# A change to a kernel

A Trainium2 kernel in Tile. Each change is traced through the code before it is run; then its result is given, and at the end why.

## The inputs

From the reference program:

~~~python
D_MODEL = 1024
BATCH = 1
SEQ = 256
DEPTH = 2
D_FF = 2816
EPS = 1e-6
Q_BLOCK = 128
NEG_INF = -1e30
MLA_HEADS = 8
MLA_NOPE_DIM = 64
MLA_ROPE_DIM = 32
MLA_V_DIM = 64
MLA_Q_RANK = 256
MLA_KV_RANK = 128
ROPE_BASE = 10000.0
DIFF_HEADS = 8
DIFF_HEAD_DIM = 32
POOL_WINDOWS = (2, 4, 8, 16)
POOL_GROUP = 128
POOL_WIDTH = POOL_GROUP * len(POOL_WINDOWS)
N_BRANCH = 3
BRANCH_WIDTH = 512
DIFF_QK = DIFF_HEADS * 2 * DIFF_HEAD_DIM
DIFF_V = DIFF_HEADS * 2 * DIFF_HEAD_DIM
GATE_WIDTH = N_BRANCH * D_MODEL
IN_SPLITS = (MLA_Q_RANK, MLA_KV_RANK, MLA_ROPE_DIM, DIFF_QK, DIFF_QK, DIFF_V, POOL_WIDTH, GATE_WIDTH)
IN_WIDTH = sum(IN_SPLITS)
HEAD_DIM = 64
D_PLE = 256
ATTN_Q_HEADS = 8
ATTN_KV_HEADS = 2
ATTN_GROUP = ATTN_Q_HEADS // ATTN_KV_HEADS
WINDOW = 128
ROPE_THETA = 500000.0
ROPE_DIM = HEAD_DIM // 4
MLSTM_HEADS = 4
MLSTM_CHUNK = 64
MLSTM_CONV = 4
GATE_CAP = 15.0
RWKV_HEADS = 4
RWKV_W_RANK = 64
RWKV_A_RANK = 64
RWKV_G_RANK = 128
RWKV_GN_EPS = 64e-5
def setup_inputs(seed=0):
    out = dict(first_inputs(seed))
    for name, value in second_inputs(seed + 1).items():
        if name != "x":
            out[name + "_2"] = value
    return out
def setup_inputs(seed=0):
    import zlib
    import numpy as np
    out = dict(_drawn_inputs(seed))
    spreads = {}
    factors = {'ffn1_norm': 2.886,
     'mla_q_norm': 8.0,
     'mla_kv_norm': 7.595,
     'diff_subln': 3.265,
     'pool_b': 3.71,
     'ffn2_norm': 3.968,
     'attn_sinks_2': 4.088,
     'mlstm_i_bias_2': 64.0,
     'rwkv_k_k_2': 34.408,
     'rwkv_ln_b_2': 8.0,
     'ln_ffn2_post_2': 3.016,
     'ln_ple_pre_2': 4.111}
    for name, (base, spread) in spreads.items():
        noise = np.random.default_rng([zlib.crc32(name.encode()), seed]).standard_normal(out[name].shape)
        drawn = base * np.exp(spread * noise) if base else spread * noise
        out[name] = __import__('jax').numpy.asarray(drawn.astype(out[name].dtype))
    for name, factor in factors.items():
        out[name] = (out[name] * factor).astype(out[name].dtype)
    return out
~~~

## The kernel

This version passes the check below. Parts that the changes do not touch are left out, as marked.

~~~python
import math
from contextlib import ExitStack, contextmanager
import numpy as np
import concourse.bass as bass
from concourse import mybir
F32 = mybir.dt.float32
F32R = mybir.dt.float32r
I32 = mybir.dt.int32
BF16 = mybir.dt.bfloat16
BF16_NP = mybir.dt.np(BF16)
AF = mybir.ActivationFunctionType
ALU = mybir.AluOpType
AX = mybir.AxisListType
PSUM = bass.MemoryType.PSUM
P = 128
T = 256
# ... lines 17 to 50 left out
def _mask_names():
    return [("cz", 256), ("sw", 256), ("lz", 256), ("bd", 128), ("mk4", 512), ("mx1", 128), ("ms", 640), ("rst", 256)]
# ... lines 53 to 58 left out
def layout(inp):
# ... lines 60 to 154 left out
    m["mk4"] = np.concatenate([up * bd, inc * bd, up * bd, inc * bd], axis=1)
    m["mx1"] = ((p[:, None] + 1 == p[None, :]) & (p[:, None] % 2 == 0)).astype(np.float32)
    ms = []
    for z in (2, 4, 8, 16, 32):
        r, q = p[:, None] // z, p[None, :] // z
        ms.append(((r == q + 1) & (q % 2 == 0)).astype(np.float32))
    m["ms"] = np.concatenate(ms, axis=1)
# ... lines 162 to 183 left out
def four(b):
    return b.rearrange("p (a t) -> p a t", a=4)
def bc(x, n):
    return x.unsqueeze(1).to_broadcast([x.shape[0], n, x.shape[1]])
class Net:
    def __init__(s, tc, ctx, A):
        s.tc, s.nc, s.A, s.n, s.tags, s.last, s.hold = tc, tc.nc, A, 0, {}, {}, {}
        nc = s.nc
        ctx.enter_context(s.phase(
# ... lines 193 to 195 left out
            dict(mm=2, st=1)))
# ... lines 197 to 213 left out
    def phase(s, name, sb, ps):
        s.n += 1
        with s.tc.tile_pool(name=f"{name}_{s.n}", bufs=1, reuse_waits="tile") as a, \
# ... lines 217 to 219 left out
            yield
            s.tags = old
    def tile(s, shape, tag, dt=F32):
        s.n += 1
        pool, bufs = s.tags[tag]
        return pool.tile(shape, dt, tag=tag, name=f"{tag}_{s.n}", bufs=bufs)
    def t2(s, tag, dt=F32):
        return s.tile([P, 2, T], tag, dt)
    def ps(s, tag):
        return s.tile([P, 512], tag)
# ... lines 230 to 235 left out
    def m(s, name, lo=0, hi=None):
        o, w = s.moff[name]
        return s.msk[:, o + lo:o + (w if hi is None else hi)]
    def fetch(s, out, ap):
        s.tc.keep_in_program_order(s.nc.sync.dma_start(out=out, in_=ap))
    def weights(s, aps, n=CH, parts=4, tags=("wh", "wl")):
# ... lines 242 to 244 left out
        for i in range(np_):
            for ap, n in zip(aps, ns):
                m = n // np_
                raws.append(s.tile([P, 1024], "raw"))
                s.fetch(raws[-1][:, :m], ap[:, i * m:(i + 1) * m])
        out = [Weight(n // parts) for n in ns]
        for i in range(parts):
            for j, w in enumerate(out):
# ... lines 253 to 256 left out
                w.parts.append((hi, lo))
        return out
    def chain(s, ins):
        i = ins.ins
# ... lines 261 to 265 left out
        return ins
    def behind(s, i, mark):
        s.tc.add_manual_dep(i.ins, mark.name, mybir.DependencyInfo(mybir.DependencyClass.NoSync, mybir.DependencyReason.DATA), reason="behind")
        return i
    def held(s, i):
        m = s.hold.get(i.ins.engine)
        return s.behind(i, m) if m is not None else i
    def mm3(s, out, w, c, n, a, start, stop, pin=lambda i: i):
        w = w.cols(c, n)
        for i, (x, y) in enumerate(((0, 0), (0, 1), (1, 0))):
            pin(s.nc.tensor.matmul(out, lhsT=w[x], rhs=a[:, y], start=start and i == 0,
                                   stop=stop and i == 2, skip_group_check=True))
    def mm2(s, bank, w, c, a, start, stop):
        hi, lo = w.cols(c, P)
        s.nc.tensor.matmul(bank, lhsT=hi, rhs=a.rearrange("p a t -> p (a t)"), start=start, stop=False, skip_group_check=True)
        s.nc.tensor.matmul(bank[:, :T], lhsT=lo, rhs=a[:, 0], start=False, stop=stop, skip_group_check=True)
# ... lines 282 to 289 left out
        def tile(k, w, b):
            for j in range(2):
                s.mm2(b[j], w, k * T + j * P, act[k], k == 0, k == 7)
# ... lines 293 to 304 left out
    def mm3t(s, out, w, c, n, a, h, start, stop):
        w = w.cols(c, n)
        for i, (x, y) in enumerate(((0, 0), (1, 0), (0, 1))):
            s.nc.tensor.matmul(out, lhsT=a[:, y, h * P:h * P + P], rhs=w[x], start=start and i == 0,
                               stop=stop and i == 2, skip_group_check=True)
# ... lines 310 to 312 left out
        def tile(k, w, b):
            width = w.m * len(w.parts) // 8
            for j in range(-(-width // P)):
                m = min(P, width - j * P)
                s.mm3(b[:m, j * T:(j + 1) * T], w, k * width + j * P, m, act[k], k == 0 and j == 0, k == 7)
# ... lines 318 to 338 left out
    def colsum(s, sq):
        b = s.ps("st")
# ... lines 341 to 344 left out
    def spread_ps(s, r, pin=lambda i: i):
        b = s.ps("st")
        for h in range(2):
            pin(s.nc.tensor.transpose(b[:, h * P:(h + 1) * P], r[:, h:h + 1].to_broadcast([P, P]), s.c("ident")))
        return b[:, :T]
    def warm(s, tag, n):
        b = s.ps(tag)
        for _ in range(n):
            s.chain(s.nc.tensor.matmul(b[:, :T].rearrange("p (a t) -> p a t", a=2), lhsT=s.zero, rhs=bc(s.zero, 2), start=True, stop=True))
# ... lines 354 to 402 left out
    def tile(n, k, pin=lambda i: i):
        if n.gain:
            a = n.act[k]
            n.s.split(a[:, 0], a[:, 1], n.s.x[:, k], n.s.v(n.gain, k), pin)
# ... lines 407 to 429 left out
    def tile(n, k, pin=lambda i: i):
        a = n.act[k]
        n.s.split(a[:, 0], a[:, 1], n.s.x[:, k], n.both[:, k:k + 1], pin)
# ... lines 433 to 458 left out
class Post:
# ... lines 460 to 462 left out
        p.held = []
    def total(p, sq, stop=False):
        s = p.s
        if p.sum is None:
            p.sum = s.ps("st")
        for h in range(2):
            s.chain(s.nc.tensor.matmul(p.sum[:, h:h + 1], lhsT=sq[:, h * P:(h + 1) * P], rhs=s.c("ones", 0, 1),
                                       start=p.n == 0 and h == 0, stop=stop, skip_group_check=True))
# ... lines 471 to 476 left out
    def step(p, o, bank, late=False):
        s = p.s
        nc = s.nc
        if o in (6, 7):
            p.sq[o] = s.tile([P, T], "csum")
            s.chain(nc.scalar.activation(p.sq[o], bank[:, o % 2], AF.Square))
            p.held.append((o, bank))
# ... lines 484 to 503 left out
    def finish(p, eps, half, nxt, out=None):
# ... lines 505 to 521 left out
        def mul(k, n):
            y = p.yg[k // 2][:, k % 2:k % 2 + n]
            s.chain(nc.vector.tensor_tensor(y, y, bc(rb, n), op=ALU.mult))
# ... lines 525 to 544 left out
def ffn(s, nrm, wg, wu, wd, evac, ws=None, ahead=None, pre=None, mid=None):
# ... lines 546 to 549 left out
    def down(j, h, last):
        w, = s.weights([wd[j]], tags=("dh", "dl") if last else ("wh", "wl"))
        if last:
            s.hold = {i.engine: i for i in made}
            ready.append(ahead and ahead())
# ... lines 555 to 565 left out
    def note(i):
        if j == NG - 1:
            made.append(i.ins)
# ... lines 569 to 576 left out
    for j in range(NG):
# ... lines 578 to 591 left out
        nc.vector.tensor_tensor(ga, ga, bc(rb, 2), op=ALU.mult)
# ... lines 593 to 609 left out
def ffn_a(s, nrm, l, f, nxt, ws=None, ahead=None, pre=None, mid=None):
    nc, A = s.nc, s.A
    with s.phase("fa", dict(t=2, **FFN_SB), FFN_PS):
        rh = []
        def evac(o, bank):
            if o % 2 == 0:
                return
            if not rh:
                rh.append(s.spread(nrm.r, 0.5))
            t = s.t2("t")
            nc.vector.tensor_tensor(t, bank, bc(rh[0], 2), op=ALU.mult)
# ... lines 621 to 626 left out
def rope_table(s, pos_ap, invf):
    nc = s.nc
    pi_ = s.tile([P, T], "row", I32)
    nc.scalar.dma_start(out=pi_, in_=pos_ap.to_broadcast([P, T]))
# ... lines 631 to 650 left out
def distances(s, pos_ap):
    nc = s.nc
    pk, pq = s.tile([P, T], "row", I32), s.tile([P, 2], "posq", I32)
    nc.scalar.dma_start(out=pk, in_=pos_ap.to_broadcast([P, T]))
# ... lines 655 to 664 left out
    for h, o in ((1, slice(0, 256)), (0, slice(256, 384))):
        ks = slice(0, 256) if h else slice(0, 128)
# ... lines 667 to 673 left out
def softmax_rows(s, sc):
    nc = s.nc
    mx, sm, rs = s.tile([P, 2], "mx"), s.tile([P, 2], "sm"), s.tile([P, 2], "rs")
    nc.vector.tensor_reduce(mx, sc, axis=AX.X, op=ALU.max, negate=True)
# ... lines 678 to 681 left out
def transposed(s, blocks):
    nc = s.nc
    b = s.ps("PT")
    for i, a in enumerate(blocks):
        nc.tensor.transpose(b[:, i * P:(i + 1) * P], a, s.c("ident"))
    t = s.tile([P, len(blocks) * P], "pT")
    nc.scalar.activation(t, b[:, :len(blocks) * P], AF.Copy)
# ... lines 689 to 698 left out
def _mix_a(s, nrm, l, nxt, ws, ahead):
# ... lines 700 to 704 left out
    r2 = bc(rb, 2)
# ... lines 706 to 731 left out
    for c in range(3):
# ... lines 733 to 741 left out
        else:
# ... lines 743 to 746 left out
            qs = s.t2("sc")
            nc.vector.tensor_tensor(qs, two(br), bc(sin, 2), op=ALU.mult)
            nc.vector.tensor_tensor(qr, qr, bc(cos, 2), op=ALU.mult)
            nc.vector.tensor_tensor(qr, qr, qs, op=ALU.add)
# ... lines 751 to 758 left out
    for t in (kT.quad(0), kT.quad(1)):
        nc.scalar.activation(t[64:96], bc(kr, 4), AF.Copy)
# ... lines 761 to 770 left out
    vm, vd = s.tile([P, 2, 512], "cc"), None
# ... lines 772 to 780 left out
    for st in range(4):
        sh = 1 << st
        dst = aa[st % 2]
        nc.vector.tensor_tensor(dst[:, st:, sh:], cur[:, st:, sh:], cur[:, st:, :T - sh], op=ALU.add)
        nc.vector.tensor_copy(dst[:, st:, :sh], cur[:, st:, :sh])
        m = s.tile([P, T], "row")
        nc.vector.scalar_tensor_tensor(m[:, 16:], dst[:, st, 16:], 0.5 / sh, pin[:, st, 16:], op0=ALU.mult, op1=ALU.subtract)
        nc.vector.tensor_tensor(m[:, :16], dst[:, st, :16], s.c("icnt", 16 * st, 16 * st + 16), op=ALU.mult)
        nc.vector.tensor_tensor(m[:, :16], m[:, :16], pin[:, st, :16], op=ALU.subtract)
        s.split(pq[st][:, 0], pq[st][:, 1], m)
# ... lines 791 to 800 left out
                                    op0=ALU.add, op1=ALU.mult)
            s.split(yp[g][:, 0], yp[g][:, 1], y)
    dqk = Wide(s, 8, "cc")
    vd = []
    def proj(j):
        if j < 4:
            b, = s.gemm([A["a_win"][l, j]], act)
            nc.vector.scalar_tensor_tensor(dqk.pair(j), two(b), 32 ** -0.5 if j < 2 else 1.0, r2, op0=ALU.mult, op1=ALU.mult)
        else:
            if not vd:
                vd.append(s.tile([P, 2, 512], "cc"))
            b = s.gemm_t(A["a_win"][l, j], act)
            for h in range(2):
                nc.scalar.activation(vd[0][:, h, (j - 4) * T:(j - 3) * T], b[:, h * T:(h + 1) * T], AF.Copy,
                                     scale=nrm.r[:, h:h + 1])
    th = Wide(s, 24, "th")
    def gate(i):
        b, = s.gemm([A["a_win"][l, 8 + i]], act)
        g = th.pair(i)
        nc.vector.tensor_tensor(g, two(b), r2, op=ALU.mult)
        nc.scalar.activation(g, g, AF.Tanh, scale=0.5)
    def mla(qt):
        nk = P * (qt + 1)
        ob = s.ps("O")
        for pr in range(4):
            b = s.ps("S")
            for e in range(2):
                nc.tensor.matmul(b[:, e * nk:(e + 1) * nk], lhsT=qT[2 * pr + e][:96, qt * P:(qt + 1) * P],
                                 rhs=kT[2 * pr + e][:96, :nk], start=True, stop=True)
            sc = s.tile([P, 2, nk], "sc")
            nc.vector.scalar_tensor_tensor(sc, two(b[:, :2 * nk]), rq[:, qt:qt + 1], bc(s.m("cz", 0 if qt else P, 256), 2),
                                           op0=ALU.mult, op1=ALU.add)
            rs = softmax_rows(s, sc)
            for e in range(2):
                nc.vector.tensor_scalar(sc[:, e], sc[:, e], rs[:, e:e + 1], None, op0=ALU.mult)
            pt = transposed(s, [sc[:, e, j * P:(j + 1) * P] for e in range(2) for j in range(qt + 1)])
            for e in range(2):
                hd = 2 * pr + e
                for j in range(qt + 1):
                    i = e * (qt + 1) + j
                    nc.tensor.matmul(ob[e * 64:e * 64 + 64, pr * P:(pr + 1) * P], lhsT=vm[:, j, hd * 64:hd * 64 + 64],
                                     rhs=pt[:, i * P:(i + 1) * P], start=j == 0, stop=j == qt, skip_group_check=True)
            if pr == 3:
                ts = slice(qt * P, (qt + 1) * P)
                hi, lo = ym.halves(0, 4)
                s.split(hi[:, :, ts], lo[:, :, ts], four(ob))
            yield
    lv = s.v(f"a_lam_{l}", 0, 4)
    lp, le, nlam = (s.tile([P, 2], "lam") for _ in range(3))
    nc.vector.tensor_tensor(lp[:32], lv[:32, 0:2], lv[:32, 2:4], op=ALU.mult)
    lb = s.ps("st")
    nc.tensor.matmul(lb[:, :2], lhsT=s.c("ones")[:32], rhs=lp[:32], start=True, stop=True)
    nc.scalar.activation(le, lb[:, :2], AF.Exp)
    nc.vector.tensor_tensor(nlam[:, 0:1], le[:, 1:2], le[:, 0:1], op=ALU.subtract)
    nc.vector.tensor_scalar(nlam[:, 0:1], nlam[:, 0:1], lam0, None, op0=ALU.subtract)
    nc.vector.tensor_scalar(nlam[:, 1:2], s.v(f"a_sub_{l}"), 1.0 - lam0, None, op0=ALU.mult)
    def diff(qt):
        nk = P * (qt + 1)
        ob = s.ps("O")
        dm = s.dist[:, 0:256] if qt else s.dist[:, 256:384]
        for j in range(4):
            qm = s.tile([P, 4, P], "qm")
            for i in range(4):
                nc.vector.tensor_scalar(qm[:, i], dqk[j][:, qt * P:(qt + 1) * P], s.c("m4", i, i + 1), None, op0=ALU.mult)
            for e in range(2):
                hd = 2 * j + e
                b = s.ps("S")
                for m in range(2):
                    nc.tensor.matmul(b[:, m * nk:(m + 1) * nk], lhsT=qm[:, 2 * e + m], rhs=dqk[4 + j][:, :nk],
                                     start=True, stop=True)
                sc = s.tile([P, 2, nk], "sc")
                nc.vector.scalar_tensor_tensor(sc, bc(dm, 2), -(2.0 ** -(hd + 1)), two(b[:, :2 * nk]), op0=ALU.mult, op1=ALU.add)
                rs = softmax_rows(s, sc)
                nc.vector.tensor_tensor(rs[:, 1:2], rs[:, 1:2], nlam[:, 0:1], op=ALU.mult)
                nc.vector.tensor_scalar(sc[:, 1], sc[:, 1], rs[:, 1:2], None, op0=ALU.mult)
# ... lines 876 to 883 stand in the diff
                    nc.scalar.activation(o, o3, AF.Square)
                    ss = s.tile([P, 8], "o8")
                    nc.vector.tensor_reduce(ss, o, axis=AX.X, op=ALU.add)
                    r, _ = s.rstd(ss, 8, 64, tv="o8", tr="o8")
                    nc.vector.tensor_tensor(o, o3, r.unsqueeze(2).to_broadcast([P, 8, 64]), op=ALU.mult)
                    tb = s.ps("PT")
                    of = o.rearrange("p a d -> p (a d)")
                    for i in range(4):
                        nc.tensor.transpose(tb[:, i * P:(i + 1) * P], of[:, i * P:(i + 1) * P], s.c("ident"))
                    ts = slice(qt * P, (qt + 1) * P)
                    for i in range(2):
                        hi, lo = yd.pair(i)
                        s.split(hi[:, :, ts], lo[:, :, ts], four(tb)[:, 2 * i:2 * i + 2], nlam[:, 1:2])
                yield
    def items():
        yield from mla(1)
        yield from mla(0)
        yield from diff(1)
        yield from diff(0)
    it = items()
    for j in range(6):
        proj(j)
        next(it)
    for i in range(12):
        gate(i)
        for _ in range(2 if i < 6 else 1):
            next(it, None)
    for _ in it:
        pass
    ma = Act(s, 8)
    mg = Wide(s, 8, "qk")
    for n, y in ((2, yp), (0, ym), (1, yd)):
        for hf in range(2):
            w, = s.weights([A["a_wbr"][l, hf * 3 + n]])
            bs = [s.ps("S" if hf else "mm"), s.ps("S" if hf else "mm")]
            for k in range(4):
                for o in range(4):
                    s.mm3(bs[o // 2][:, (o % 2) * T:(o % 2 + 1) * T], w, k * 512 + o * P, P,
                          y[k], k == 0 and o % 2 == 0, k == 3)
            for i in range(2):
                g, m = th.pair(4 * n + 2 * hf + i), mg.pair(2 * hf + i)
                if n == 2:
                    nc.vector.scalar_tensor_tensor(m, g, 1.0, two(bs[i]), op0=ALU.add, op1=ALU.mult)
                else:
                    t = s.t2("sc")
                    nc.vector.scalar_tensor_tensor(t, g, 1.0, two(bs[i]), op0=ALU.add, op1=ALU.mult)
                    nc.vector.tensor_tensor(m, m, t, op=ALU.add)
                if n == 1:
                    s.split(*ma.pair(2 * hf + i), m, 0.5)
    def add(b, ps):
        xs = s.x[:, 2 * b:2 * b + 2]
        nc.vector.tensor_tensor(xs, xs, two(ps), op=ALU.add)
        nxt.step(b)
    b0, b1 = s.gemm([A["a_wout"][l, 0], A["a_wout"][l, 1]], ma)
    add(0, b0)
    add(1, b1)
    ws = [s.weights([A["a_wout"][l, j]]) for j in (2, 3)]
    ready = ahead()
    for j in (2, 3):
        b, = s.gemm(None, ma, ("S",), ws=ws[j - 2])
        add(j, b)
    nxt.finish()
    return ready
def rwkv(s, nrm, l, rb, first, wrk, yh, yl):
    nc, A = s.nc, s.A
    act, r2 = nrm.act, bc(rb, 2)
    U = Wide(s, 8, "ra")
    def shift(j, b):
        u, d = s.t2("ud"), s.t2("ud")
        nc.vector.tensor_tensor(u, two(b), r2, op=ALU.mult)
        nc.vector.tensor_tensor(d[:, :, 1:], u[:, :, :T - 1], u[:, :, 1:], op=ALU.subtract)
        nc.vector.tensor_scalar(d[:, :, 0:1], u[:, :, 0:1], -1.0, None, op0=ALU.mult)
        for i in range(2):
            nc.vector.scalar_tensor_tensor(U[2 * j + i], d[:, i], s.v(f"b_mu_{l}", 2 * j + i), u[:, i], op0=ALU.mult, op1=ALU.add)
    half, omk, gam = s.tile([P, 4], "half"), s.tile([P, 2], "omk"), s.tile([P, 2, 4], "gam")
# ... lines 959 to 964 left out
    nc.scalar.activation(tw[:64], U[6][:64], AF.Tanh)
    nc.scalar.activation(tw[64:], U[6][64:], AF.Copy)
    nc.scalar.activation(sg, U[7], AF.Tanh, scale=0.5)
    nc.vector.tensor_scalar(sg, sg, 1.0, None, op0=ALU.add)
    yield
    bw, ba = s.ps("rw"), s.ps("rw")
# ... lines 971 to 980 left out
    LE = s.tile([P, 2, 2, T], "ra")
    L, E = LE[:, 0], LE[:, 1]
    for j in range(2):
        nc.vector.tensor_tensor_scan(L[:, j], s.m("rst"), lw[:, j], 0.0, op0=ALU.mult, op1=ALU.add)
    nc.scalar.activation(E, L, AF.Exp)
    Ei, Ep = s.t2("el"), s.t2("el")
    nc.scalar.activation(Ei, L, AF.Exp, scale=-1.0)
    ep4, l4, e4 = (x.rearrange("p a (c t) -> p a c t", c=4) for x in (Ep, L, E))
    nc.vector.memset(ep4[:, :, :, 0:1], 1.0)
    for j in range(2):
        nc.scalar.activation(ep4[:, j, :, 1:], l4[:, j, :, :63], AF.Exp)
    nc.vector.tensor_copy(gam.unsqueeze(3), e4[:, :, :, 63:64])
    yield
    shift(1, b1)
    b2, = s.gemm([A["b_win_r"][l, 2]], act)
    k3 = U.pair(1)
    sq, kk = s.t2("el"), s.t2("el")
    for j in range(2):
        kc = s.v(f"b_kk_{l}", j)
        nc.scalar.activation(sq[:, j], U[2 + j], AF.Square, scale=kc)
        nc.vector.tensor_scalar(kk[:, j], U[2 + j], kc, None, op0=ALU.mult)
    bs = s.ps("st")
    for h in range(2):
        for j in range(2):
            nc.tensor.matmul(bs[:, (2 * h + j) * 2:(2 * h + j) * 2 + 2], lhsT=sq[:, j, h * P:(h + 1) * P], rhs=s.c("m2"),
                             start=True, stop=True)
    v8, rn = s.tile([P, 8], "t8"), s.tile([P, 8], "t8")
    nc.vector.tensor_scalar(v8, bs[:, :8], 1e-24, None, op0=ALU.max)
    nc.gpsimd.tensor_tensor(rn, v8, s.mhalf[:, :8], op=ALU.pow)
    yield
    bn = s.ps("rw")
    rx = s.tile([P, 8, 64], "ud")
    nc.vector.tensor_copy(rx, rn.unsqueeze(2).to_broadcast([P, 8, 64]))
    rxf = rx.rearrange("p a d -> p (a d)")
    for j in range(2):
        for h in range(2):
            q = (2 * h + j) * 2
            nc.tensor.transpose(bn[:, j * T + h * P:j * T + (h + 1) * P], rxf[:, q * 64:(q + 2) * 64], s.c("ident"))
    k2 = s.t2("el")
    for j in range(2):
        nc.vector.tensor_scalar(k2[:, j], a[:, j], s.v(f"b_ka_{l}", j), omk[:, j:j + 1], op0=ALU.mult, op1=ALU.add)
    nc.vector.tensor_tensor(k2, k2, k3, op=ALU.mult)
    nc.vector.tensor_tensor(kk, kk, two(bn), op=ALU.mult)
    AR, BK = s.tile([P, 4, 2, P], "rp"), s.tile([P, 2, 2, T], "ra")
    v4 = lambda x: x.rearrange("p a (h t) -> p (a h) t", h=2)
    nc.vector.scalar_tensor_tensor(AR[:, :, 0], v4(kk), -1.0, v4(Ep), op0=ALU.mult, op1=ALU.mult)
    nc.vector.tensor_tensor(kk, kk, a, op=ALU.mult)
    nc.vector.tensor_tensor(BK[:, 0], kk, Ei, op=ALU.mult)
    nc.vector.tensor_tensor(BK[:, 1], k2, Ei, op=ALU.mult)
    BKm = [s.tile([P, 2, 2, T], "ra") for _ in range(2)]
    nc.vector.tensor_scalar(BKm[0], BK, s.c("m2", 0, 1), None, op0=ALU.mult)
    nc.scalar.activation(BKm[1], BK, AF.Copy, scale=s.c("m2", 1, 2))
    shift(0, b0)
    nc.vector.tensor_tensor(AR[:, :, 1], v4(U.pair(0)), v4(E), op=ALU.mult)
    shift(2, b2)
    yield
    bon = s.tile([P, 2, 2, T], "rp")
    for j in range(2):
        nc.vector.scalar_tensor_tensor(bon[:, 0, j], U[j], s.v(f"b_rk_{l}", j), k2[:, j], op0=ALU.mult, op1=ALU.mult)
    bb = s.ps("rw")
    bdf = s.tile([P, P], "bdf")
    nc.vector.tensor_copy(bdf, s.m("bd"))
    nc.tensor.matmul(bb, lhsT=bdf, rhs=bon[:, 0].rearrange("p a t -> p (a t)"), start=True, stop=True)
    nc.vector.tensor_tensor(bon[:, 0], two(bb), U.pair(2), op=ALU.mult)
    bg = s.ps("rw")
    for j in range(2):
        nc.tensor.matmul(bg[:, j * T:(j + 1) * T], lhsT=wrk[:, 512 + j * P:512 + (j + 1) * P], rhs=sg, start=True, stop=True)
    nc.scalar.activation(bon[:, 1], two(bg), AF.Copy, scale=0.5)
    for j in range(2):
        nc.scalar.activation(bon[:, 0, j], bon[:, 0, j], AF.Identity, bias=s.v(f"b_lnb_{l}", j))
    yield
    def tok(dst, f):
        b = s.ps("rw")
        for h in range(2):
            for j in range(2):
                nc.tensor.transpose(b[:, (2 * h + j) * P:(2 * h + j + 1) * P], f(j, h), s.c("ident"))
        nc.scalar.activation(dst, two(b), AF.Copy)
# ... lines 1058 to 1081 stand in the diff
            nc.vector.tensor_tensor(X[:, o], un[2 * h + i][:, :, T:T + P], bc(s.m("mx1"), 2), op=ALU.mult)
        o = slice(4 * h, 4 * h + 4)
        nc.vector.tensor_tensor(X[:, o], X[:, o], nb4(s.c("ident")), op=ALU.add)
        b = s.ps("rw")
        for i in range(4):
            nc.tensor.transpose(b[:, i * P:(i + 1) * P], X[:, 4 * h + i], s.c("ident"))
        nc.scalar.activation(T_[:, o], four(b), AF.Copy)
    yield
    tok(At, lambda j, h: AR[:, 2 * j + h, 0])
    tok(Vt, lambda j, h: U[4 + j][:, hs(h)])
    for st in range(5):
        for h in range(2):
            o = slice(4 * h, 4 * h + 4)
# ... lines 1095 to 1110 stand in the diff
                for i in range(4):
                    nc.tensor.transpose(b[:, i * P:(i + 1) * P], X[:, 4 * h + i], s.c("ident"))
                nc.scalar.activation(T_[:, 4 * h:4 * h + 4], four(b), AF.Copy)
        yield
    MV = s.t2("el")
# ... lines 1116 to 1122 stand in the diff
    for u in range(8):
        h, j, e, c = u // 4, (u % 4) // 2, u % 2, u % 4
        nc.tensor.matmul(b[e * 64:e * 64 + 64, (2 * h + j) * P:(2 * h + j + 1) * P], lhsT=At[:, h, c * 64:c * 64 + 64],
                         rhs=X[:, u], start=True, stop=True, skip_group_check=True)
    nc.scalar.activation(TA, four(b), AF.Copy)
    yield
    ub, yb = s.ps("rw"), s.ps("rw")
# ... lines 1130 to 1137 stand in the diff
        mu, ss = s.tile([P, 4], "t8"), s.tile([P, 4], "t8")
        nc.vector.tensor_reduce(mu, y4, axis=AX.X, op=ALU.add)
        nc.vector.tensor_scalar(mu, mu, 1.0 / 64, None, op0=ALU.mult)
        yc, sq = s.tile([P, 4, 64], "el"), s.tile([P, 4, 64], "el")
        nc.vector.tensor_tensor(yc, y4, b4(mu), op=ALU.subtract)
        nc.scalar.activation(sq, yc, AF.Square)
        nc.vector.tensor_reduce(ss, sq, axis=AX.X, op=ALU.add)
        rg, _ = s.rstd(ss, 4, 64, 64e-5, "t8", "t8")
        nc.vector.tensor_tensor(yc, yc, b4(rg), op=ALU.mult)
        yield
        ycf = yc.rearrange("p a d -> p (a d)")
        b = s.ps("rw")
        for j in range(2):
            nc.tensor.transpose(b[:, j * P:(j + 1) * P], ycf[:, j * P:(j + 1) * P], s.c("ident"))
        o = s.tile([P, 2, P], "el")
        for j in range(2):
            nc.vector.scalar_tensor_tensor(o[:, j], b[:, j * P:(j + 1) * P], s.v(f"b_lnw_{l}", j), bon[:, 0, j, hs(h)],
                                           op0=ALU.mult, op1=ALU.add)
        nc.vector.tensor_tensor(o, o, bon[:, 1, :, hs(h)], op=ALU.mult)
        s.split(yh[:, :, hs(h)], yl[:, :, hs(h)], o)
    Us = s.t2("el")
    S = None
    s.mark = {}
    for c in range(4):
        h, rs = c // 2, slice((c % 2) * 64, (c % 2) * 64 + 64)
        if S is not None:
            for j in range(2):
                o = slice(h * T + j * P, h * T + (j + 1) * P)
                ins = nc.tensor.matmul(ub[rs, o], lhsT=TA[:, 2 * h + j, rs], rhs=S[:, j], start=False, stop=True, skip_group_check=True)
            s.mark[f"ub{c}"] = ins.ins
        nc.scalar.activation(Us[rs, h], ub[rs, h * T:(h + 1) * T], AF.Copy)
        if S is not None:
            for j in range(2):
                o = slice(h * T + j * P, h * T + (j + 1) * P)
                nc.tensor.matmul(yb[rs, o], lhsT=AR[:, 2 * j + h, 1, rs], rhs=S[:, j], start=False, stop=False, skip_group_check=True)
        if c < 3:
            sb = s.ps("st")
            for j in range(2):
                o = slice(j * P, (j + 1) * P)
                nc.tensor.matmul(sb[:, o], lhsT=Kt[rs, h, o], rhs=Vt[rs, h, o], start=j == 0, stop=False, skip_group_check=True)
            for j in range(2):
                o = slice(j * P, (j + 1) * P)
                ins = nc.tensor.matmul(sb[:, o], lhsT=Bt[rs, h, o], rhs=Us[rs, h, o], start=False, stop=True, skip_group_check=True)
            s.mark[f"st{c}"] = ins.ins
            S1 = s.tile([P, 2, P], "S_")
            for j in range(2):
                g = gam[:, j, c:c + 1]
                nc.vector.scalar_tensor_tensor(S1[:, j], sb[:, j * P:(j + 1) * P], g, s.m("bd"), op0=ALU.mult, op1=ALU.mult)
                if S is not None:
                    nc.vector.scalar_tensor_tensor(S1[:, j], S[:, j], g, S1[:, j], op0=ALU.mult, op1=ALU.add)
            S = S1
# ... lines 1189 to 1196 stand in the diff
                pass
        yield
    gn = norm(1)
    next(gn)
    yield
    next(gn, None)
def mlstm(s, nrm, l, rb, wif, yh, yl):
    nc, A = s.nc, s.A
    act, r2 = nrm.act, bc(rb, 2)
    b, = s.gemm(None, act, ws=wif)
    gi, gf, one = (s.tile([4, T], "row") for _ in range(3))
    bi = s.tile([P, 2], "t8")
    nc.vector.tensor_scalar(bi[:4, 0:1], s.v(f"b_ib_{l}")[:4], 1.0 / 15, None, op0=ALU.mult)
    nc.vector.tensor_scalar(bi[:4, 1:2], s.v(f"b_fb_{l}")[:4], 1.0 / 15, None, op0=ALU.mult)
    nc.vector.tensor_tensor(gi, b[0:4, :T], rb[0:4], op=ALU.mult)
    nc.vector.tensor_tensor(gf, b[32:36, :T], rb[32:36], op=ALU.mult)
    nc.scalar.activation(gi, gi, AF.Tanh, bias=bi[:4, 0:1], scale=1.0 / 15)
    nc.scalar.activation(gf, gf, AF.Tanh, bias=bi[:4, 1:2], scale=1.0 / 15)
    nc.scalar.activation(gf, gf, AF.Exp, scale=-15.0)
    nc.scalar.activation(gf, gf, AF.Ln, bias=1.0)
    nc.vector.memset(one, 1.0)
    G, M = s.tile([4, T], "row"), s.tile([4, T], "row")
    nc.vector.tensor_tensor_scan(G, one, gf, 0.0, op0=ALU.mult, op1=ALU.subtract)
    nc.vector.scalar_tensor_tensor(gi, gi, 15.0, G, op0=ALU.mult, op1=ALU.subtract)
    nc.vector.tensor_tensor_scan(M, one, gi, NEG, op0=ALU.mult, op1=ALU.max)
    nc.vector.scalar_tensor_tensor(G, G, -1.0, M, op0=ALU.mult, op1=ALU.subtract)
    nc.vector.tensor_scalar(M, M, -1.0, None, op0=ALU.mult)
    yield
    bt = s.ps("PT")
    for i, x in enumerate((gi, G)):
        for h in range(2):
            nc.tensor.transpose(bt[:, (2 * i + h) * 4:(2 * i + h) * 4 + 4], x[:4, h * P:(h + 1) * P], s.c("ident")[:4, :4])
    cm = s.tile([P, 16], "cm")
    nc.scalar.activation(cm[:, 0:8], bt[:, 0:8], AF.Copy)
    nc.scalar.activation(cm[:, 8:16], bt[:, 8:16], AF.Exp)
    qk = s.tile([P, 4, T], "att")
    for c in range(2):
        b, = s.gemm([A["b_win_m"][l, c]], act)
        x, t = s.t2("sc"), s.t2("sc")
        nc.vector.tensor_tensor(x, two(b), r2, op=ALU.mult)
        for i in range(2):
            cv = lambda j: s.v(f"b_cv_{l}", 4 * j + 2 * c + i)
            o = qk[:, 2 * c + i]
            nc.scalar.activation(o, x[:, i], AF.Copy, scale=cv(3))
            for j in range(3):
                d = 3 - j
                nc.vector.scalar_tensor_tensor(o[:, d:], x[:, i, :T - d], cv(j), o[:, d:], op0=ALU.mult, op1=ALU.add)
        o = qk[:, 2 * c:2 * c + 2]
        nc.scalar.activation(t, o, AF.Tanh, scale=0.5)
        nc.vector.scalar_tensor_tensor(o, t, 1.0, o, op0=ALU.add, op1=ALU.mult)
        yield
    qm = s.tile([P, 2, 2, T], "att")
    for e in range(2):
        nc.scalar.activation(qm[:, e], qk[:, 0:2], AF.Copy, scale=s.c("m2", e, e + 1))
    va = s.tile([P, 2, 4, 65], "va")
    b = s.gemm_t(A["b_win_m"][l, 2], act)
    nc.vector.memset(va[:, :, :, 64:65], 1.0)
    for h in range(2):
        nc.scalar.activation(va[:, h, :, 0:64], b[:, h * T:(h + 1) * T].rearrange("p (a d) -> p a d", a=4), AF.Copy,
                             scale=nrm.r[:, h:h + 1])
    yield
    bo, = s.gemm([A["b_win_m"][l, 3]], act)
    so = s.t2("so")
    nc.vector.tensor_tensor(so, two(bo), r2, op=ALU.mult)
    nc.scalar.activation(so, so, AF.Tanh, scale=0.5)
    yield
    nu = s.tile([P, 2, 4, 65], "nu")
    nb = None
    for hd in range(4):
        j, e = hd // 2, hd % 2
        bm = s.ps("PT")
        nc.tensor.matmul(bm[:, :T], lhsT=s.c("ident")[:4, hd:hd + 1].to_broadcast([4, P]), rhs=M[:4], start=True, stop=True)
        wm = s.tile([P, 384], "sc")
        nc.vector.scalar_tensor_tensor(wm[:, :T], s.m("lz"), NEG, bm[:, :T], op0=ALU.mult, op1=ALU.add)
        nc.vector.scalar_tensor_tensor(wm[:, T:], s.m("lz", 0, P), NEG, bm[:, P:T], op0=ALU.mult, op1=ALU.add)
        nc.scalar.activation(wm[:, :T], wm[:, :T], AF.Exp, bias=cm[:, hd:hd + 1])
        nc.scalar.activation(wm[:, T:], wm[:, T:], AF.Exp, bias=cm[:, 4 + hd:5 + hd])
        b = s.ps("S")
        nc.tensor.matmul(b[:, :T], lhsT=qk[:, 2 + j, :P], rhs=qm[:, e, j], start=True, stop=True)
        nc.tensor.matmul(b[:, T:T + P], lhsT=qk[:, 2 + j, P:], rhs=qm[:, e, j, P:], start=True, stop=True)
        nc.vector.scalar_tensor_tensor(wm, b[:, :384], 1.0 / 32, wm, op0=ALU.mult, op1=ALU.mult)
# ... lines 1278 to 1286 stand in the diff
    n8 = nu.rearrange("p h a d -> p (h a) d")
    num = n8[:, :, 0:64]
    de, ss, t8 = s.tile([P, 8], "t8"), s.tile([P, 8], "t8"), s.tile([P, 8], "t8")
    q8 = s.tile([P, 8, 64], "sc")
    nc.scalar.activation(q8, num, AF.Square)
    nc.vector.tensor_reduce(ss, q8, axis=AX.X, op=ALU.add)
    den = n8[:, :, 64:65]
    nc.vector.scalar_tensor_tensor(de.unsqueeze(2), den, -1.0, den, op0=ALU.mult, op1=ALU.max)
    nc.vector.tensor_tensor(de, de, cm[:, 8:16], op=ALU.max)
    nc.vector.reciprocal(de, de)
    nc.vector.tensor_tensor(t8, de, de, op=ALU.mult)
    nc.vector.tensor_tensor(ss, ss, t8, op=ALU.mult)
    rr, _ = s.rstd(ss, 8, 64, EPS, "t8", "t8")
    nc.vector.tensor_tensor(rr, rr, de, op=ALU.mult)
    h8 = s.tile([P, 8, 64], "sc")
    nc.vector.tensor_tensor(h8, num, rr.unsqueeze(2).to_broadcast([P, 8, 64]), op=ALU.mult)
    yield
    nf = h8.rearrange("p a d -> p (a d)")
    b = s.ps("PT")
    for h in range(2):
        for j in range(2):
            nc.tensor.transpose(b[:, (2 * j + h) * P:(2 * j + h + 1) * P], nf[:, (2 * h + j) * P:(2 * h + j + 1) * P], s.c("ident"))
    nc.vector.scalar_tensor_tensor(so, so, 1.0, two(b), op0=ALU.add, op1=ALU.mult)
    hg = s.tile([P, 2], "t8")
    nc.vector.tensor_scalar(hg, s.v(f"b_mn_{l}", 0, 2), 0.5, None, op0=ALU.mult)
    for j in range(2):
        s.split(yh[:, j], yl[:, j], so[:, j], hg[:, j:j + 1])
    yield
def swa(s, nrm, l, rb, yh, yl):
    nc, A = s.nc, s.A
    act, r2 = nrm.act, bc(rb, 2)
    cos, sin = s.cs2
    sk = s.tile([P, 8], "sink")
    s.fetch(sk, A["b_sink"][l].to_broadcast([P, 8]))
    def rope(x, n):
        b = s.ps("PT")
        nc.tensor.matmul(b[:, :n * T], lhsT=s.c("rot2"), rhs=x.rearrange("p a t -> p (a t)"), start=True, stop=True)
        t = s.tile([P, n, T], "sc")
        nc.vector.tensor_tensor(t, b[:, :n * T].rearrange("p (a t) -> p a t", a=n), bc(sin, n), op=ALU.mult)
        nc.vector.tensor_tensor(x, x, bc(cos, n), op=ALU.mult)
        nc.vector.tensor_tensor(x, x, t, op=ALU.add)
    b, = s.gemm([A["b_win_akv"][l]], act)
    kv = s.t2("sc")
    nc.vector.tensor_tensor(kv, two(b), r2, op=ALU.mult)
    bv = s.ps("S")
    for h in range(2):
        nc.tensor.transpose(bv[:, h * P:(h + 1) * P], kv[:, 1, h * P:(h + 1) * P], s.c("ident"))
    vt = s.tile([P, 2, P], "vt")
    nc.scalar.activation(vt, bv[:, :T].rearrange("p (a t) -> p a t", a=2), AF.Copy)
    rope(kv[:, 0:1], 1)
    km = s.t2("km")
    for e in range(2):
        nc.vector.tensor_scalar(km[:, e], kv[:, 0], s.c("m2", e, e + 1), None, op0=ALU.mult)
    yield
    q = s.tile([P, 4, T], "att")
    for c in range(2):
        b, = s.gemm([A["b_win_aq"][l, c]], act)
        nc.vector.scalar_tensor_tensor(q[:, 2 * c:2 * c + 2], two(b), 0.125, r2, op0=ALU.mult, op1=ALU.mult)
        rope(q[:, 2 * c:2 * c + 2], 2)
        yield
    for qt in (1, 0):
        nk = P * (qt + 1)
        ob = s.ps("O")
        for i in range(4):
            b = s.ps("S")
            for e in range(2):
                nc.tensor.matmul(b[:, e * nk:(e + 1) * nk], lhsT=q[:, i, qt * P:(qt + 1) * P], rhs=km[:, e, :nk],
                                 start=True, stop=True)
            sc = s.tile([P, 2, nk], "sc")
            nc.vector.scalar_tensor_tensor(sc, bc(s.m("sw", 0 if qt else P, 256), 2), NEG, two(b[:, :2 * nk]),
                                           op0=ALU.mult, op1=ALU.add)
            mx, sm, es, rs = (s.tile([P, 2], "t8") for _ in range(4))
            sk2 = sk[:, 2 * i:2 * i + 2]
            nc.vector.tensor_reduce(mx, sc, axis=AX.X, op=ALU.max)
            nc.vector.tensor_tensor(mx, mx, sk2, op=ALU.max)
# ... lines 1362 to 1370 left out
            pt = transposed(s, [sc[:, e, j * P:(j + 1) * P] for e in range(2) for j in range(qt + 1)])
            for e in range(2):
                for j in range(qt + 1):
                    n = e * (qt + 1) + j
                    nc.tensor.matmul(ob[e * 64:e * 64 + 64, i * P:(i + 1) * P], lhsT=vt[:, j, e * 64:e * 64 + 64],
                                     rhs=pt[:, n * P:(n + 1) * P], start=j == 0, stop=j == qt, skip_group_check=True)
            if i == 3:
                ts = slice(qt * P, (qt + 1) * P)
                s.split(yh[:, :, ts], yl[:, :, ts], four(ob))
            yield
def ahead_b(s, l):
    return lambda: s.weights([s.A["b_win_r"][l, j] for j in (3, 1, 0)])
def mix_b(s, nrm, l, nxt, ws, ahead):
    nc, A = s.nc, s.A
    with s.phase("mb", dict(ra=7, rp=4, el=6, ud=2, sg=1, half=1, omk=1, gam=1, S_=2, bdf=1, t8=12), dict(rw=2)):
        wrk = s.tile([P, 768], "ra")
        s.fetch(wrk, A["b_wrk"][l])
        wif = s.weights([A["b_win_if"][l]], 512, 1, ("el", "el"))
        first = s.gemm(None, nrm.act, ("mm", "mm", "rw"), ws=ws)
        rb = s.spread(nrm.r)
        y = Act(s, 8)
        rw = rwkv(s, nrm, l, rb, first, wrk, *y.pair(3))
        next(rw)
        with s.phase("mb1", dict(att=2, va=1, cm=1, so=1, nu=1, sink=1, km=1, vt=1, sc=3, pT=1), dict(S=1, PT=1, O=1)):
            ml = mlstm(s, nrm, l, rb, wif, *y.pair(2))
            sw = swa(s, nrm, l, rb, *y.halves(0, 4))
            def items():
                yield from ml
                yield from sw
# ... lines 1400 to 1408 left out
            for _ in items():
                next(rw, None)
# ... lines 1411 to 1413 left out
            for _ in rw:
# ... lines 1415 to 1442 left out
def block_b(s, n, ws, out):
# ... lines 1444 to 1446 left out
    for l in range(DEPTH):
# ... lines 1448 to 1453 left out
        with s.phase("pl", dict(pj=2), {}):
# ... lines 1455 to 1463 left out
            def early():
                pt = s.t2("ga")
                s.fetch(pt, A["pT"][l])
                pa.append(s.tile([P, 2, 2, T], "pt", F32R))
                s.split(pa[0][:, :, 0], pa[0][:, :, 1], pt)
# ... lines 1469 to 1472 left out
            with s.phase("fb", dict(yg=4, er=1, pt=1, ph=4, pl=4, **FFN_SB), FFN_PS):
                ws = ffn_b(s, n, l, 2, m, ws, ahead, early, proj)
            with s.phase("pg", dict(yg=4, pg=2), dict(pgb=4, up=1)):
                post = Post(s, f"b_plo_{l}")
                def gate(k, n, ps):
                    g = s.t2("pg")[:, :n]
                    nc.vector.tensor_tensor(g, ps, bc(rb, n), op=ALU.mult)
# ... lines 1480 to 1487 left out
                bs = s.gemm(None, m.act, ("mm", "mm", "pgb"), ws=ws, mid=lambda: rb.append(s.spread(m.r)))
# ... lines 1489 to 1539 left out
~~~

## The check

Each version is built for the chip and then run in the instruction-level simulator with its race detector on. The run must end, and the outputs must be finite and agree with the reference within bounds. A version can fail by a data race, a semaphore race, a deadlock, NaN or inf, wrong values, a read of memory that it has not written, or a refusal by the build. The simulator fills memory that was never written with NaN and refuses most reads of bytes that still belong to an earlier tile. Tile gives a tile its slot at its first write; tiles of one tag take their slots in the order in which the code first writes them, while other ready work may be reordered; a deadlock over slots is found when the kernel is built.

## Change 1, to the kernel above

~~~diff
--- before.py
+++ after.py
@@ -876,8 +876,9 @@
                 nc.vector.scalar_tensor_tensor(sc[:, 0], sc[:, 0], rs[:, 0:1], sc[:, 1], op0=ALU.mult, op1=ALU.add)
                 pt = transposed(s, [sc[:, 0, i * P:(i + 1) * P] for i in range(qt + 1)])
                 for i in range(qt + 1):
-                    nc.tensor.matmul(ob[:, hd * 64:hd * 64 + 64], lhsT=pt[:, i * P:(i + 1) * P],
-                                     rhs=vd[0][:, i, hd * 64:hd * 64 + 64], start=i == 0, stop=i == qt, skip_group_check=True)
+                    for q in range(2):
+                        nc.tensor.matmul(ob[q * 64:q * 64 + 64, hd * 64:hd * 64 + 64], lhsT=pt[:, i * P + q * 64:i * P + q * 64 + 64],
+                                         rhs=vd[0][:, i, hd * 64:hd * 64 + 64], start=i == 0, stop=i == qt, skip_group_check=True)
                 if hd == 7:
                     o3 = ob.rearrange("p (a d) -> p a d", a=8)
                     o = s.tile([P, 8, 64], "qm")
@@ -1058,24 +1059,36 @@
     tA, tV = s.tile([P, 2, 2, T], "rp"), s.tile([P, 2, 2, T], "rp")
     Bt, Kt, At, Vt = tA[:, 0], tA[:, 1], tV[:, 0], tV[:, 1]
     hs = lambda h: slice(h * P, (h + 1) * P)
+    qs = [slice(q * 64, q * 64 + 64) for q in range(2)]
+    def diag(x, o, q):
+        return x[q, o, q]
+    def blocks(out, lhs, rhs, start=True, stop=True):
+        for q in qs:
+            ins = nc.tensor.matmul(out(q), lhsT=lhs[:, q], rhs=rhs(q), start=start, stop=stop, skip_group_check=True)
+        return ins
     un = []
     for h in range(2):
         for j in range(2):
+            b = s.ps("rw")
+            t = s.tile([P, 2, 512], "ra")
+            nc.gpsimd.memset(t, 0.0)
             for e in range(2):
-                u = 4 * h + 2 * j + e
-                b = s.ps("rw")
-                rhs = AR[:, 2 * j + h].rearrange("p a t -> p (a t)")
-                nc.tensor.matmul(b[:, 0:T], lhsT=BKm[e][:, 1, j, hs(h)], rhs=rhs, start=True, stop=True)
-                nc.tensor.matmul(b[:, T:], lhsT=BKm[e][:, 0, j, hs(h)], rhs=rhs, start=True, stop=True)
-                if u % 2 == 0:
-                    un.append(s.tile([P, 2, 512], "ra"))
-                nc.vector.tensor_tensor(un[u // 2][:, u % 2], b, s.m("mk4"), op=ALU.mult)
+                for i in range(2):
+                    for q in qs:
+                        nc.tensor.matmul(b[q, e * T + i * P:e * T + (i + 1) * P], lhsT=BKm[e][:, 1 - i, j, h * P + q.start:h * P + q.stop],
+                                         rhs=AR[:, 2 * j + h, :, q], start=True, stop=True, skip_group_check=True)
+            for q in qs:
+                nc.vector.tensor_tensor(t.rearrange("p e (i t) -> p e i t", i=4)[q, :, :, q],
+                                        b.rearrange("p (e i t) -> p e i t", e=2, i=4)[q],
+                                        four(s.m("mk4"))[q, :, q].unsqueeze(1).to_broadcast([64, 2, 4, 64]), op=ALU.mult)
+            un.append(t)
             yield
     unit = lambda u, i: un[u // 2][:, u % 2, i * P:(i + 1) * P]
     nb4 = lambda x: bc(x, 4)
     tok(Kt, lambda j, h: BK[:, 1, j, hs(h)])
     tok(Bt, lambda j, h: BK[:, 0, j, hs(h)])
     X, T_, Z = (s.tile([P, 8, P], "ra") for _ in range(3))
+    nc.gpsimd.memset(Z, 0.0)
     for h in range(2):
         for i in range(2):
             o = slice(4 * h + 2 * i, 4 * h + 2 * i + 2)
@@ -1095,16 +1108,18 @@
             b = s.ps("rw")
             for i in range(4):
                 u = 4 * h + i
-                nc.tensor.matmul(b[:, i * P:(i + 1) * P], lhsT=unit(u, 2), rhs=T_[:, u], start=True, stop=True)
-            nc.vector.tensor_tensor(Z[:, o], four(b), nb4(s.m("ms", st * P, (st + 1) * P)), op=ALU.mult)
+                blocks(lambda q: b[q, i * 64:i * 64 + 64], unit(u, 2), lambda q: T_[:, u, q])
+            for q in qs:
+                nc.vector.tensor_tensor(diag(Z, o, q), four(b[:, :T])[q], bc(s.m("ms", st * P, (st + 1) * P)[q, q], 4), op=ALU.mult)
         yield
         for h in range(2):
             o = slice(4 * h, 4 * h + 4)
             b = s.ps("rw")
             for i in range(4):
                 u = 4 * h + i
-                nc.tensor.matmul(b[:, i * P:(i + 1) * P], lhsT=Z[:, u], rhs=X[:, u], start=True, stop=True)
-            nc.vector.tensor_tensor(X[:, o], X[:, o], four(b), op=ALU.add)
+                blocks(lambda q: b[q, i * 64:i * 64 + 64], Z[:, u], lambda q: X[:, u, q])
+            for q in qs:
+                nc.vector.tensor_tensor(diag(X, o, q), diag(X, o, q), four(b[:, :T])[q], op=ALU.add)
         if st < 4:
             for h in range(2):
                 b = s.ps("rw")
@@ -1116,7 +1131,7 @@
     b = s.ps("rw")
     for u in range(8):
         h, c = u // 4, u % 4
-        nc.tensor.matmul(b[:, u * 64:u * 64 + 64], lhsT=unit(u, 0), rhs=Vt[:, h, c * 64:c * 64 + 64], start=True, stop=True)
+        blocks(lambda q: b[q, u * 64:u * 64 + 64], unit(u, 0), lambda q: Vt[:, h, c * 64:c * 64 + 64])
     nc.scalar.activation(MV, two(b), AF.Copy)
     TA = s.tile([P, 4, P], "el")
     b = s.ps("rw")
@@ -1130,8 +1145,7 @@
     for b, lf, rf in ((ub, lambda u: X[:, u], MV), (yb, lambda u: unit(u, 1), Vt)):
         for u in range(8):
             h, c = u // 4, u % 4
-            nc.tensor.matmul(b[:, u * 64:u * 64 + 64], lhsT=lf(u), rhs=rf[:, h, c * 64:c * 64 + 64],
-                             start=u == 0, stop=False, skip_group_check=True)
+            blocks(lambda q: b[q, u * 64:u * 64 + 64], lf(u), lambda q: rf[:, h, c * 64:c * 64 + 64], u == 0, False)
     def norm(h):
         y4 = yb.rearrange("p (a d) -> p a d", a=8)[:, 4 * h:4 * h + 4]
         b4 = lambda x: x.unsqueeze(2).to_broadcast([P, 4, 64])
@@ -1189,8 +1203,7 @@
         if c % 2:
             for i in range(4):
                 u = 4 * h + i
-                ins = nc.tensor.matmul(yb[:, u * 64:u * 64 + 64], lhsT=unit(u, 3), rhs=Us[:, h, i * 64:i * 64 + 64],
-                                       start=False, stop=True, skip_group_check=True)
+                ins = blocks(lambda q: yb[q, u * 64:u * 64 + 64], unit(u, 3), lambda q: Us[:, h, i * 64:i * 64 + 64], False)
             s.mark[f"u{c}"] = ins.ins
         if c == 2:
             for _ in norm(0):
@@ -1278,9 +1291,10 @@
         if e == 0:
             nb = s.ps("O")
         o0, o1 = (slice((2 * h + e) * 65, (2 * h + e) * 65 + 65) for h in range(2))
-        nc.tensor.matmul(nb[:, o0], lhsT=wm[:, 0:P], rhs=va[:, 0, hd], start=True, stop=True, skip_group_check=True)
-        nc.tensor.matmul(nb[:, o1], lhsT=wm[:, P:T], rhs=va[:, 0, hd], start=True, stop=False, skip_group_check=True)
-        nc.tensor.matmul(nb[:, o1], lhsT=wm[:, T:], rhs=va[:, 1, hd], start=False, stop=True, skip_group_check=True)
+        for o, k, h, start, stop in ((o0, 0, 0, True, True), (o1, P, 0, True, False), (o1, T, 1, False, True)):
+            for q in range(2):
+                nc.tensor.matmul(nb[q * 64:q * 64 + 64, o], lhsT=wm[:, k + q * 64:k + q * 64 + 64], rhs=va[:, h, hd], start=start,
+                                 stop=stop, skip_group_check=True)
         if e == 1:
             nc.scalar.activation(nu[:, :, 2 * j:2 * j + 2], nb[:, :260].rearrange("p (h a d) -> p h a d", h=2, a=2), AF.Copy)
         yield
~~~

### Trace

1. The hunks in the diff's order.
 - `diff(qt)`: each `ob` matmul (tag "O") becomes two, for output partitions 0-63 and 64-127.
 - `rwkv`, `un` loop: one "rw" bank per (h, j) instead of one per (h, j, e). A new `t` (tag "ra", [P, 2, 512]) is cleared by GpSimd before the matmuls, and only its diagonal 64-blocks are then written.
 - `rwkv`, after `X, T_, Z`: `nc.gpsimd.memset(Z, 0.0)` is added.
 - Doubling loop: products of 64-column blocks in the first 256 columns of a "rw" bank; diagonal writes to Z and X.
 - MV, `ub`/`yb` and the closing `yb` update go through `blocks`.
 - `mlstm`: the `nb` matmuls are split by output half.

2. `diff`. For i = 0, q = 0 the lhsT is `pt[:, 0:64]` and the output is `ob[0:64, hd*64:...]`; for q = 1 it is `pt[:, 64:128]` into `ob[64:128]`. K stays 128 and the start partitions are 0 and 64, both legal column positions. Does a start flag harm an open sum? Each q clears only its own two quadrants. With qt = 1 the order is i=0 q0, i=0 q1, i=1 q0, i=1 q1, so the second clear leaves quadrants 0-1 alone. The PSUM page of the Trainium skill makes the cleared region bank × written quadrants. No fault here.

3. `un` loop, values. The output is `b[q, e*T + i*P : ...+P]`, and rhs `AR[:, 2j+h, :, q]` is [128, 2, 64], so 128 columns. The column is e*256 + i*128 + a*64 + t. Read as `p (e i t)` with i=4, the index is 2i + a: K·A, K·R, B·A, B·R, since lhsT takes `1 - i` (1 = K, 0 = B). The old layout and `mk4` (up, inc, up, inc) have the same order. Destination `t[q, :, :, q]`, PSUM input and mask are all [64, 2, 4, 64]. `unit(u, i)` reads `un[u // 2][:, u % 2]`, where u//2 = 2h+j and u%2 = e, so four tiles are appended in the right order. GpSimd writes SBUF only, which is legal.

4. Slots of "ra" in this loop. The pool has `ra=7`. Tiles of the tag up to here are `wrk`, U (U[4..5] in particular), `LE`, `BK` and two `BKm`. `un[3]` is now cleared before the (1, 1) matmuls read `BKm[0]` and `BKm[1]`. Does that lock? Those matmuls write `b` and do not read `t`, so they can run while the memset waits for a release of `BKm[0]`. The multiply into `t` follows both. This place makes progress.

5. Slots of "ra" after the loop. The order of first writes in the old code was X (`nc.vector.tensor_tensor(X[:, o], ...)`), then T_ (`nc.scalar.activation(T_[:, o], four(b), AF.Copy)`), then Z in `for st in range(5)`. The added memset makes the order Z, X, T_. What is live when T_ is first written?
 - un[0..3]: 4 slots. `unit(u, 2)`, `unit(u, 0)`, `unit(u, 1)` and `unit(u, 3)` are read later.
 - Z: 1, cleared already and read in the doubling loop.
 - X: 1.
 - T_: 1.
 - The tile holding U[4], U[5]: at least 1, because `tok(Vt, lambda j, h: U[4 + j][:, hs(h)])` stands after the T_ copies.
 That is 8 against 7. The old code had un 4, X, T_ and U, exactly 7, and Z took U's slot after `tok(Vt)`. The body of `Wide` is left out, but the sum holds whether U is one tile, two or four, since the piece with U[4] needs one slot in every case. BK, BKm, LE and wrk are all free by then (`tok(Kt)`, `tok(Bt)` and the `un` matmuls are their last reads), so they help no further.

6. Can the scheduler get round it by running `tok(Vt)` before the T_ copy? `tok` takes `b = s.ps("rw")`, and `mix_b` gives `rw=2`; the inner phase lists S, PT, O and not rw. The "rw" tiles are first written in code order:
 - X transposes, h=0: bank slot A, released only after `activation(T_[:, 0:4], ...)`.
 - X transposes, h=1: bank slot B, released only after `activation(T_[:, 4:8], ...)`.
 - `tok(At)`: needs A or B.
 - `tok(Vt)`: comes after `tok(At)` in the same tag.
 The T_ copy waits for a "ra" slot; the only one that can still be freed is U's; U's last readers are the `tok(Vt)` transposes; they wait for a "rw" slot behind `tok(At)`; A and B are held until the T_ copies run. The cycle closes.

7. Could Z give way? Its memset has no data input, but first writes of one tag keep code order, so Z precedes X and T_. T_ cannot be placed ahead of it. If Z waits, X and T_ wait too, and nothing else frees U. Could the mlstm or swa work, which the generators interleave, release a "ra" or "rw" slot? Their printed lines use PT, S, O, sc, t8, att and similar tags, none of them ra or rw. The cycle stands on every schedule.

8. "rp": AR, bon, tA and tV fill `rp=4`, unchanged.

9. Doubling values. `blocks` gives `b[q, i*64:...] = unit[:, q].T @ T_[:, u, q]` with K = 128. Off-diagonal rows of `t`, Z and X are zero from the memsets (X is built from `un` and the identity), so the diagonal block equals the full product. `four(b[:, :T])[q]` is [64, 4, 64] and the `ms` slice `[q, q]` is broadcast to match. All columns read were written.

10. `ub`/`yb`: start is true only at u = 0, once per q, so each half clears its own quadrants before any write there; later u's overwrite where the bits are clear. The closing `yb` calls pass start False, stop True. `s.mark` keeps the last instruction, q = 1, behind q = 0 in TensorE order.

11. `mlstm`: per q the sequence is o0 start, o1 start, o1 accumulate. The clear for o1 comes after o0 is complete, and o1's bits stay set until its second product. Values agree.

12. Ranking. The arithmetic of every rewritten product holds. The one fault is Z's early first write, which raises the demand of "ra" to 8 of 7 slots while both "rw" banks wait on T_. It is certain and is met while slots are assigned, before any simulation. The forecast is a deadlock over slots found by the build.

Verdict before the run: it deadlocks (chance of passing: 4 in 100).

### Result

The version deadlocked.

~~~text
DeadlockException: Deadlock detected!
Tile ra_3928_18843 (needed by I-18854, InstActivation from kernel.py::1101) is waiting for a slot of tag 'ra' of pool 'mb_3777' (bufs=7); all of that tag's slots are held by ra_3793_18153, ra_3903_18706, ra_3910_18738, ra_3915_18769, ra_3921_18800, ra_3927_18842, ra_3929_18844.
Tile rw_3939_18882 (needed by I-18883, InstMatmult from kernel.py::1057) is waiting for a slot of tag 'rw' of pool 'mbp_3777' (bufs=2); all of that tag's slots are held by rw_3930_18849, rw_3931_18858.
Tile raw_4156_20059 (needed by I-20060, InstDMACopy from kernel.py::240) is waiting for a slot of tag 'raw' of pool 'net_1' (bufs=4); all of that tag's slots are held by raw_4136_19971, raw_4137_19973, raw_4146_20039, raw_4147_20041.
Tile wh_4138_19975 (needed by I-19977, InstActivation from kernel.py::361) is waiting for a slot of tag 'wh' of pool 'net_1' (bufs=8); all of that tag's slots are held by wh_4097_19755, wh_4099_19759, wh_4101_19763, wh_4103_19767, wh_4107_19775, wh_4109_19779, wh_4111_19783, wh_4113_19787.
If the tiles on a line above must be live at the same time, raise bufs= for their tag or give some of them another tag.
  line 1549, in kernel: with tile.TileContext(nc, schedule_with_timeline_sim=True) as tc:
~~~

## Trying a fix

Steps 5 to 7: seven of 7 `ra` slots are held, likely ra_3929 being Z, while T_ (ra_3928) waits; rw_3939 waits behind rw_3930 and rw_3931. Z's clear must follow `tok(Vt)` but precede the doubling writes; dropping it leaves NaN blocks.

~~~diff
--- before.py
+++ after.py
@@ -1089,5 +1089,4 @@
     tok(Bt, lambda j, h: BK[:, 0, j, hs(h)])
     X, T_, Z = (s.tile([P, 8, P], "ra") for _ in range(3))
-    nc.gpsimd.memset(Z, 0.0)
     for h in range(2):
         for i in range(2):
@@ -1103,4 +1102,5 @@
     tok(At, lambda j, h: AR[:, 2 * j + h, 0])
     tok(Vt, lambda j, h: U[4 + j][:, hs(h)])
+    nc.gpsimd.memset(Z, 0.0)
     for st in range(5):
         for h in range(2):
~~~

The first writes become X, T_, Z again. Four `un` tiles, X, T_ and the U piece make exactly 7; `tok(Vt)` then frees U's slot for the clear, and the diagonal writes to Z follow it. No tile is added. The remaining risk is a fault that the build's stop hid: a slot cycle further on, or a race or wrong value in the split matmuls. Their printed shapes, start flags and zero blocks agree, so this weighs little. Chance of passing: 89 in 100.

The patched version passed the check.

The run confirms that the patched version builds, ends and agrees in value, in the simulator and not on a chip. Moving the clear cures the fault. The try's "must follow `tok(Vt)`" is stricter than the slot rule: with `ra=7` and `tok(Vt)` left behind the T_ copies, the clear has to come after the first write of T_. Placed between the T_ copies and `tok(Vt)`, it could wait for U's slot while `tok(Vt)` runs, as the clear of `un[3]` in step 4 waits for the release of `BKm[0]`. That placement was not run. Raising `ra=7` is another place, its space untested. The try's "dropping it leaves NaN blocks" was not run: Z reuses a written slot, so a refused read is likelier than NaN.

## Why change 1 failed

The check's stated rule decides: a tile takes its slot at its first write, and first writes within one tag keep code order. Before the change, Z's first write stood in `for st in range(5)`, behind `tok(Vt, lambda j, h: U[4 + j][:, hs(h)])`. It also stood behind the first write of T_. X and T_ therefore took their slots first, the T_ copies released the "rw" banks, and `tok(Vt)` could run and free U's slot for Z. The added memset gave Z the slot that T_ needed.

On a chip. The build stops while the instructions are being ordered, so no program exists and nothing reaches a chip.

The trace in hindsight. Steps 5 to 7 decided it, and the count in step 5 holds. One remark in step 5 is false: it names `tok(Kt)`, `tok(Bt)` and the `un` matmuls as the last reads of BK, BKm, LE and wrk. In the printed lines LE is last read by the multiply into `AR[:, :, 1]`, and wrk by the `bg` matmuls. Both reads come earlier, so the count does not change.

Step 5 left open how `Wide` splits U; the held list leaves one slot for it. Step 7 judged the interleaved generators from printed lines only, with the bodies of `gemm` and `gemm_t` left out; the message names no other holder of "ra" or "rw". The failing version stopped before the values argued in steps 2, 3, 9, 10 and 11 could be run. The patched version keeps those lines and passed with them together, which tests no hunk alone.

To carry over. When a clearing memset or any other write becomes the earlier first write of a tile, recount the live tiles of its tag at that write and at each later first write of the tag, and trace whether the last reader of the tile due for release needs another tag's slot held by the waiting instruction.
